# A change to a kernel

A Trainium2 kernel in Tile. Each change is traced through the code before it is run; then its result is given, and at the end why.

## The inputs

From the reference program:

~~~python
D_MODEL = 1024
BATCH = 1
SEQ = 256
DEPTH = 1
MIX_WIDTH = D_MODEL
MLA_WIDTH = MIX_WIDTH // 2
RET_WIDTH = MIX_WIDTH - MLA_WIDTH
MLA_HEADS = 4
MLA_NOPE_DIM = 128
MLA_ROPE_DIM = 64
MLA_QK_DIM = MLA_NOPE_DIM + MLA_ROPE_DIM
MLA_V_DIM = MLA_WIDTH // MLA_HEADS
MLA_Q_RANK = 256
MLA_KV_RANK = 128
Q_BLOCK = 128
RET_HEADS = 4
RET_HEAD_DIM = RET_WIDTH // RET_HEADS
RET_CHUNK = 128
MEM_TOKENS = 256
CROSS_HEADS = 4
CROSS_HEAD_DIM = D_MODEL // CROSS_HEADS
N_GROUPS = 4
EXPERTS_PER_GROUP = 8
N_EXPERTS = N_GROUPS * EXPERTS_PER_GROUP
TOP_K = 2
EXPERT_FF = 256
ROPE_BASE = 10000.0
EPS = 1e-6
NEG_INF = -1e30
IN_SPLITS = (MLA_Q_RANK, MLA_KV_RANK, MLA_ROPE_DIM, RET_WIDTH, RET_WIDTH, RET_WIDTH, RET_WIDTH)
IN_COLS = sum(IN_SPLITS)
DEPTH_2 = 2
HEAD_DIM = 64
FOX_HEADS = 8
FOX_WIDTH = FOX_HEADS * HEAD_DIM
POOL_GROUPS = 4
POOL_WINDOWS = (2, 4, 8, 16)
POOL_WIDTH = D_MODEL - FOX_WIDTH
POOL_GROUP_DIM = POOL_WIDTH // POOL_GROUPS
RWKV_HEADS = D_MODEL // HEAD_DIM
def setup_inputs(seed=0):
    out = dict(first_inputs(seed))
    for name, value in second_inputs(seed + 1).items():
        if name != "x":
            out[name + "_2"] = value
    return out
def setup_inputs(seed=0):
    import zlib
    import numpy as np
    out = dict(_drawn_inputs(seed))
    spreads = {}
    factors = {'mla_q_norm_g': 7.082,
     'mla_kv_norm_g': 8.0,
     'mla_q_qk_g': 8.0,
     'mla_k_qk_g': 8.0,
     'ret_gn_g': 13.815,
     'cross_norm_g': 8.0,
     'mem_norm_g': 4.01,
     'cross_q_qk_g': 4.271,
     'cross_k_qk_g': 4.673,
     'hy_f_bias_2': 21.808,
     'hy_q_gain_2': 118.944,
     'hy_k_gain_2': 123.4,
     'rw_k_k_2': 200.0,
     'rw_ln_b_2': 200.0,
     'moe_norm_g': 8.0,
     'router_b_group': 8.0,
     'router_b_expert': 8.0,
     'ffn_norm_2': 3.246,
     'hy_pool_scale_2': 33.063,
     'rw_w0_2': 3.654,
     'rw_w1_2': 8.0,
     'rw_w2_2': 8.0,
     'rw_a0_2': 2.776,
     'rw_a1_2': 3.354,
     'rw_a2_2': 3.321,
     'rw_k_a_2': 20.662,
     'rw_r_k_2': 2.979,
     'rw_ln_w_2': 44.842}
    for name, (base, spread) in spreads.items():
        noise = np.random.default_rng([zlib.crc32(name.encode()), seed]).standard_normal(out[name].shape)
        drawn = base * np.exp(spread * noise) if base else spread * noise
        out[name] = __import__('jax').numpy.asarray(drawn.astype(out[name].dtype))
    for name, factor in factors.items():
        out[name] = (out[name] * factor).astype(out[name].dtype)
    return out
~~~

## The kernel

This version passes the check below. Parts that the changes do not touch are left out, as marked.

~~~python
import math
from contextlib import ExitStack
import numpy as np
import concourse.bass as bass
import concourse.tile as tile
from concourse import mybir
F32 = mybir.dt.float32
F32R = mybir.dt.float32r
I32 = mybir.dt.int32
AF = mybir.ActivationFunctionType
ALU = mybir.AluOpType
AX = mybir.AxisListType
PSUM = bass.MemoryType.PSUM
P = 128
D = 1024
T = 256
NEG = -1e30
EPS = 1e-6
NRAW = 5
CW = 1024
def make_consts():
    c = {}
# ... lines 23 to 27 left out
    c["invf"] = np.tile(np.concatenate(inv)[None, :], (P, 1)).astype(f32)
# ... lines 29 to 36 left out
    c["iota"] = np.tile(np.concatenate([np.arange(32), 4 - np.arange(4), 8 - np.arange(8)])[None, :], (P, 1)).astype(f32)
# ... lines 38 to 40 left out
    tt = np.arange(T)
# ... lines 42 to 65 left out
class Feat:
    def __init__(self, b, nk, tag, bufs):
        self.h = []
        for k in range(0, nk, 4):
            n = min(4, nk - k)
            self.h.append(
                [
                    b.pp.tile([P, n * T], F32R, tag=f"{tag}{s}", bufs=bufs, name=b.nm(tag)).rearrange("p (k c) -> p k c", k=n)
                    for s in range(2)
                ]
            )
    def k(self, k, lo=0, hi=T):
        return [self.h[k // 4][s][:, k % 4, lo:hi] for s in range(2)]
    def blk(self, k, n, lo=0, hi=T):
        return [self.h[k // 4][s][:, k % 4 : k % 4 + n, lo:hi] for s in range(2)]
class FeatView:
    def __init__(self, f, k0):
        self.f, self.k0 = f, k0
    def k(self, k, lo=0, hi=T):
        return self.f.k(self.k0 + k, lo, hi)
class Block:
    def __init__(self, ctx, tc, I, C, out, dbg=None, phases="ABCDEFG"):
        self.ctx, self.tc, self.nc, self.I, self.C, self.out = ctx, tc, tc.nc, I, C, out
        self.dbg = dbg or {}
        e = ctx.enter_context
        self.cp = e(tc.tile_pool(name="cp", bufs=1))
        self.wp = e(tc.tile_pool(name="wp", bufs=1))
        self.ap = e(tc.tile_pool(name="ap", bufs=1))
        self.small = e(tc.tile_pool(name="small", bufs=1))
        self.pa = e(tc.tile_pool(name="pa", bufs=4, space=PSUM))
        self.pb = e(tc.tile_pool(name="pb", bufs=4, space=PSUM))
# ... lines 97 to 100 left out
        if "A" in phases or "B" in phases:
            with tc.tile_pool(name="pM", bufs=1) as self.pm:
                if "A" in phases:
                    with tc.tile_pool(name="pA", bufs=1) as self.pp:
                        x = self.phase_a(x, "B" in phases)
                    self.dump("xA", x)
                if "B" in phases:
                    with tc.tile_pool(name="pB", bufs=1) as self.pp:
# ... lines 109 to 112 left out
        if "C" in phases:
            with tc.tile_pool(name="pC", bufs=1) as self.pp:
                x = self.phase_c(x)
            self.dump("xC", x)
        for l, (a, b) in enumerate(("DE", "FG")):
            if a in phases:
                with tc.tile_pool(name="p" + a, bufs=1) as self.pp:
                    x = (self.phase_d, self.phase_f)[l](x)
                self.dump("x" + a, x)
            if b in phases:
                with tc.tile_pool(name="p" + b, bufs=1) as self.pp:
                    x = self.ffn(x, l)
                self.dump("x" + b, x)
        if out is not None:
            ov = out[0].rearrange("(t p) d -> p t d", p=P)
            for t in range(2):
                for c in range(2):
                    self.nc.sync.dma_start(ov[:, t, c * 512 : (c + 1) * 512], x[:, t, c * 512 : (c + 1) * 512])
    def nm(self, s="t"):
        self.n += 1
        return f"{s}_{self.n}"
    def t(self, shape, tag, bufs=1, dt=F32):
        pool = self.small if shape[-1] * (shape[1] if len(shape) > 2 else 1) <= 32 else self.pp
        return pool.tile(list(shape), dt, tag=tag, bufs=bufs, name=self.nm(tag))
    def s2(self, n, p=P):
        return self.pp.tile([P, 512], F32, tag="s2", bufs=self.n2, name=self.nm("s2"))[:p, :n]
    def s4(self, n, p=P):
        return self.pp.tile([P, 1024], F32, tag="s4", bufs=self.n4, name=self.nm("s4"))[:p, :n]
    def psa(self, w=512):
        return self.pa.tile([P, 512], F32, tag="acc", name=self.nm("acc"))[:, :w]
    def psb(self, w=512, p=P):
        return self.pb.tile([P, 512], F32, tag="ps", name=self.nm("ps"))[:p, :w]
    def dump(self, name, ap):
        if name in self.dbg:
            self.nc.sync.dma_start(self.dbg[name], ap)
    def dump_tm(self, name, ap, dst=None):
        if name in self.dbg:
            self.nc.sync.dma_start(self.dbg[name].rearrange("(t p) n -> p t n", p=P), ap)
    def mm(self, out, lhsT, rhs, start, stop):
        self.nc.tensor.matmul(out, lhsT, rhs, start=start, stop=stop, skip_group_check=True)
    def mm3(self, out, a, b, start, stop):
        self.mm(out, a[0], b[0], start, False)
        self.mm(out, a[0], b[1], False, False)
        self.mm(out, a[1], b[0], False, stop)
    def tr(self, out, in_):
        k = in_.shape[0]
        self.nc.tensor.transpose(out, in_, self.ident[:k, :k])
    def act(self, out, in_, func=AF.Copy, **kw):
        self.nc.scalar.activation(out, in_, func, **kw)
    def tt(self, out, a, b, op):
        self.nc.vector.tensor_tensor(out, a, b, op)
    def stt(self, out, a, s, b, op0=ALU.mult, op1=ALU.mult):
        self.nc.vector.scalar_tensor_tensor(out, a, s, b, op0, op1)
    def ts(self, out, a, s1, s2=None, op0=ALU.mult, op1=None):
        if op1 is None:
            self.nc.vector.tensor_scalar(out, a, s1, None, op0)
        else:
            self.nc.vector.tensor_scalar(out, a, s1, s2, op0, op1)
    def rstd(self, ssq, scale, eps, bufs=2):
        n = ssq.shape[1]
        v = self.t([P, 16], "rs_v", 4)[:, :n]
        self.ts(v, ssq, scale, eps, ALU.mult, ALU.add)
        r = self.t([P, 16], "rs_r", 6)[:, :n]
        self.nc.gpsimd.tensor_tensor(r, v, self.mhalf[:, :n], ALU.pow)
        return r
    def split(self, src, tag="f", bufs=2):
        shape = list(src.shape)
        n = int(np.prod(shape[1:]))
        a = self.pp.tile([P, n], F32R, tag=tag + "1", bufs=bufs, name=self.nm(tag))
        b = self.pp.tile([P, n], F32R, tag=tag + "2", bufs=bufs, name=self.nm(tag))
        if len(shape) == 3:
            a = a.rearrange("p (a b) -> p a b", a=shape[1])
            b = b.rearrange("p (a b) -> p a b", a=shape[1])
        self.split_to(a, b, src)
        return a, b
    def split_to(self, a, b, src):
        self.nc.scalar.copy(a, src)
        self.tt(b, src, a.bitcast(F32), ALU.subtract)
    def vec_b(self, ap, n, tag="vb", bufs=1):
        v = self.pp.tile([P, n], F32, tag=tag, bufs=bufs, name=self.nm(tag))
        self.nc.gpsimd.dma_start(v, ap.partition_broadcast(P))
        return v
    def wchunk(self, w, k0, nk, c0, ncol):
        r = self.wp.tile([P, CW], F32, tag="w", bufs=NRAW, name=self.nm("w"))
        r = r[:, : nk * ncol].rearrange("p (k c) -> p k c", k=nk)
        self.nc.sync.dma_start(r, w[k0 * P : (k0 + nk) * P, c0 : c0 + ncol].rearrange("(k p) c -> p k c", p=P))
        return r
    def wsplit(self, r):
# ... lines 201 to 203 left out
        for k0 in range(0, nk, step):
            n = min(step, nk - k0)
            w = max(self.sw, ncol)
            ab = [
                self.pp.tile([P, w], F32R, tag=f"w{s}", bufs=self.nw, name=self.nm("ws"))[: r.shape[0], : n * ncol].rearrange("p (k c) -> p k c", k=n)
# ... lines 209 to 212 left out
        return out
    def lin_tm(self, f, w, c0, ncol, nk, evac):
        ps = [self.psa(ncol) for _ in range(2)]
        step = min(nk, CW // ncol)
        for k0 in range(0, nk, step):
            kk = min(step, nk - k0)
            w12 = self.wsplit(self.wchunk(w, k0, kk, c0, ncol))
            for k in range(kk):
                for t in range(2):
                    self.mm3(
                        ps[t],
                        f.k(k0 + k, t * P, (t + 1) * P),
                        w12[k],
                        k0 + k == 0,
                        k0 + k == nk - 1,
                    )
        for t in range(2):
            evac(t, ps[t])
    def consts(self):
        nc = self.nc
        self.k = {}
        for name in ("ident", "causal", "invf"):
            a = self.C[name]
            tl = self.cp.tile(list(a.shape), F32, name="c_" + name)
            nc.scalar.dma_start(tl, a)
            self.k[name] = tl
        self.ident = self.k["ident"]
        self.mhalf = self.cp.tile([P, 16], F32, name="mhalf")
        nc.vector.memset(self.mhalf, -0.5)
    def load_x(self):
        x = self.ap.tile([P, 2, D], F32, tag="x", bufs=1, name=self.nm("x"))
        self.nc.sync.dma_start(x, self.I["x"][0].rearrange("(t p) d -> p t d", p=P))
        return x
    def to_fm(self, src, nk, f, t, k0=0):
        for b in range(0, nk, 4):
            m = min(4, nk - b)
            ps = self.psb(m * P)
            for j in range(m):
                self.tr(ps[:, j * P : (j + 1) * P], src[:, (b + j) * P : (b + j + 1) * P])
            pv = ps.rearrange("p (k c) -> p k c", k=m)
            self.split_to(*f.blk(k0 + b, m, t * P, (t + 1) * P), pv)
    def new_f(self, nk=8, tag="f", bufs=None):
        return Feat(self, nk, tag, bufs or self.nf)
    def norm_fm(self, x, gain, n=D):
        gb = self.vec_b(gain, n)
        f = self.new_f(n // P)
        for t in range(2):
            sq = self.pp.tile([P, D], F32, tag="junk", bufs=1, name=self.nm("junk"))[:, :n]
            ss = self.t([P, 1], "ss", 4)
            self.act(sq, x[t], AF.Square, accum_out=ss)
            r = self.rstd(ss, 1.0 / n, EPS)
            xn = self.s4(n)
            self.stt(xn, x[t], r, gb)
            self.to_fm(xn, n // P, f, t)
        return f
    def ssq_heads(self, src, H, W):
        sq = (self.s2 if H * W <= 512 else self.s4)(H * W).rearrange("p (h w) -> p h w", h=H)
        self.act(sq, src, AF.Square)
        ss = self.t([P, 16], "ssh", 4)[:, :H]
        self.nc.vector.tensor_reduce(ss, sq, AX.X, ALU.add)
        return ss
# ... lines 274 to 284 left out
        kk = self.t([P, 2, n], "angk", 1)
        self.ts(kk, ang, 1.0 / (2 * math.pi))
        magic = 12582912.0
        self.ts(kk, kk, magic, op0=ALU.add)
        self.ts(kk, kk, magic, op0=ALU.subtract)
# ... lines 290 to 299 left out
        self.act(cos, ang, AF.Sin, scale=0.5)
# ... lines 301 to 303 left out
    def rope(self, out, x, t, half, H, off):
        c = self.cos[:, t, off : off + half].unsqueeze(1).broadcast_to([P, H, half])
        s = self.sin[:, t, off : off + half].unsqueeze(1).broadcast_to([P, H, half])
        m = self.s2(H * 2 * half).rearrange("p (h w) -> p h w", h=H)
        x1, x2 = x[:, :, :half], x[:, :, half:]
        self.tt(m[:, :, :half], x2, s, ALU.mult)
        self.tt(m[:, :, half:], x1, s, ALU.mult)
        o = self.s2(H * 2 * half).rearrange("p (h w) -> p h w", h=H)
        self.tt(o[:, :, :half], x1, c, ALU.mult)
        self.tt(o[:, :, half:], x2, c, ALU.mult)
        self.tt(out[:, :, :half], o[:, :, :half], m[:, :, :half], ALU.subtract)
        self.tt(out[:, :, half:], o[:, :, half:], m[:, :, half:], ALU.add)
    def softmax(self, ps, n, H, scale, diag=None):
        if diag is None:
            src = ps
# ... lines 319 to 327 left out
        nm = self.t([P, 8], "nmx", 4)[:, :H]
# ... lines 329 to 338 left out
    def phase_a(self, x, with_memory):
        nc, I = self.nc, self.I
        f = self.norm_fm([x[:, 0, :], x[:, 1, :]], I["attn_norm_g"][0])
        self.rope_tables()
        W = I["w_in"][0]
# ... lines 344 to 353 left out
        for t in range(2):
            ss = self.t([P, 2], "ss", 4)
            sq = self.pp.tile([P, D], F32, tag="junk", bufs=1, name=self.nm("junk"))
# ... lines 357 to 364 left out
        kT = self.t([P, 4, T], "rkT", 1)
        def rope_fm(dst):
            def go(t, ps):
                r = self.s2(512).rearrange("p (h n) -> p h n", h=4)
                self.rope(r, ps.rearrange("p (h w) -> p h w", h=4), t, 64, 4, 32)
                pt = self.psb(512)
                for h in range(4):
                    self.tr(pt[:, h * P : (h + 1) * P], r[:, h, :])
                self.act(dst[:, :, t * P : (t + 1) * P], pt.rearrange("p (h c) -> p h c", h=4))
            return go
# ... lines 375 to 385 left out
    def lin_res(self, f, w, x):
        y = x
        def res(c):
            def go(t, ps):
                self.tt(y[:, t, c * 512 : (c + 1) * 512], ps, x[:, t, c * 512 : (c + 1) * 512], ALU.add)
            return go
        for c in range(2):
            self.lin_tm(f, w, 512 * c, 512, 8, res(c))
        return y
    def mla(self, cb, fc, gq, gk):
        nc, I = self.nc, self.I
# ... lines 397 to 403 left out
        for t in range(2):
            pe = cb[:, t, 384:448]
            sq = self.pp.tile([P, D], F32, tag="junk", bufs=1, name=self.nm("junk"))
# ... lines 407 to 414 left out
        def put(dst, src, w, t, h0, H):
            ts_ = slice(t * P, (t + 1) * P)
            if w == P:
                ps = self.psb(H * P)
                for h in range(H):
                    self.tr(ps[:, h * P : (h + 1) * P], src[:, h, :P])
                self.act(dst[:, h0 : h0 + H, ts_], ps.rearrange("p (h c) -> p h c", h=H))
            else:
                ps = self.psb(P)
                self.tr(ps, src.rearrange("p h w -> p (h w)"))
                self.act(dst[:, h0 // 2, ts_], ps)
        def q_evac(h0):
            def go(t, ps):
                qv = ps.rearrange("p (h w) -> p h w", h=2)
                rq = self.rstd(self.ssq_heads(qv, 2, 192), 1.0 / 192, EPS)
                qn = self.s2(384).rearrange("p (h w) -> p h w", h=2)
                for h in range(2):
                    self.stt(qn[:, h, :], qv[:, h, :], rq[:, h : h + 1], gq)
                qr = self.s2(128).rearrange("p (h w) -> p h w", h=2)
                self.rope(qr, qn[:, :, 128:], t, 32, 2, 0)
                put(qTn, qn, P, t, h0, 2)
                put(qTr, qr, 64, t, h0, 2)
            return go
        def kv_evac(h0):
            def go(t, ps):
                kvv = ps.rearrange("p (h w) -> p h w", h=2)
                ssk = self.ssq_heads(kvv[:, :, :P], 2, P)
                self.act(v[:, h0 : h0 + 2, t, :], kvv[:, :, P:])
                ssk2 = self.t([P, 16], "ssh", 4)[:, :2]
                self.ts(ssk2, ssk, sps[t], op0=ALU.add)
                rk = self.rstd(ssk2, 1.0 / 192, EPS)
                kn = self.s2(256).rearrange("p (h w) -> p h w", h=2)
                for h in range(2):
                    self.stt(kn[:, h, :], kvv[:, h, :P], rk[:, h : h + 1], gk[:, :P])
                kr = self.s2(128).rearrange("p (h w) -> p h w", h=2)
                for h in range(2):
                    self.ts(kr[:, h, :], prs[t][:, 0, :], rk[:, h : h + 1])
                put(kTn, kn, P, t, h0, 2)
                put(kTr, kr, 64, t, h0, 2)
# ... lines 454 to 459 left out
        scale = 192.0 ** -0.5
# ... lines 461 to 488 left out
        return mix
    def retention(self, qT, kT, rv, rg, dm, gg, mix):
        dm = dm.rearrange("p (h c) -> p h c", h=4)
        s0 = self.t([P, 4, T], "pT0", 1)
# ... lines 493 to 498 left out
        ps = self.psb(512)
# ... lines 500 to 514 left out
    def head_norm_fm(self, dst, gain, c):
        def go(t, ps):
            pv = ps.rearrange("p (h w) -> p h w", h=2)
            r = self.rstd(self.ssq_heads(pv, 2, 256), 1.0 / 256, EPS)
            n = self.s2(512)
            for h in range(2):
                self.stt(n[:, h * 256 : (h + 1) * 256], pv[:, h, :], r[:, h : h + 1], gain)
            pt = self.psb(512)
            for j in range(4):
                self.tr(pt[:, j * P : (j + 1) * P], n[:, j * P : (j + 1) * P])
            self.act(dst[:, 4 * c : 4 * c + 4, t * P : (t + 1) * P], pt.rearrange("p (h c) -> p h c", h=4))
        return go
    def memory(self):
        nc, I = self.nc, self.I
# ... lines 529 to 533 left out
        self.ckT = self.pm.tile([P, 8, T], F32, name="ckT")
        self.cv = self.pm.tile([P, 2, D], F32, name="cv")
        W = I["cross_w_kv"][0]
# ... lines 537 to 541 left out
        nc, I = self.nc, self.I
# ... lines 543 to 571 left out
    def phase_c(self, x):
        nc, I = self.nc, self.I
        NB = 9
        ones, strict, iota = (self.pp.tile([P, n], F32, name="c_" + k) for k, n in (("ones", P), ("strict", P), ("iota", 44)))
        for tl, k in ((ones, "ones"), (strict, "strict"), (iota, "iota")):
            nc.gpsimd.dma_start(tl, self.C[k])
        bb = self.pp.tile([P, 36], F32, name="rb")
        nc.gpsimd.dma_start(bb[:, :4], I["router_b_group"][0].partition_broadcast(P))
        nc.gpsimd.dma_start(bb[:, 4:], I["router_b_expert"][0].partition_broadcast(P))
        wr = self.pp.tile([P, 8, 36], F32, name="wr")
# ... lines 582 to 585 left out
        def load(i):
# ... lines 587 to 590 left out
            w = self.pp.tile([P, 4, 512], F32, tag="we", bufs=NB, name=self.nm("we"))
# ... lines 592 to 601 left out
        hm = [self.pp.tile([P, D], F32, name=f"hm{t}") for t in range(2)]
        lg = self.pp.tile([P, 2, 36], F32, name="lg")
        for t in range(2):
            sq = self.pp.tile([P, D], F32, tag="junk", bufs=1, name=self.nm("junk"))
# ... lines 606 to 619 left out
        A, G = self.route(lg, bb, iota)
        pos = self.pp.tile([P, 2, 32], F32, name="pos")
        over = self.pp.tile([P, 2, 32], F32, name="over")
# ... lines 623 to 634 left out
        mx = self.pp.tile([P, 1], F32, name="mxc")
        nc.vector.tensor_reduce(mx, cnt, AX.X, ALU.max)
        mxi = self.pp.tile([P, 1], I32, name="mxi")
        nc.vector.tensor_copy(mxi, mx)
        Pm = [self.pp.tile([P, D], F32, name=f"Pm{t}") for t in range(2)]
        PG = [self.pp.tile([P, D], F32, name=f"PG{t}") for t in range(2)]
# ... lines 641 to 694 left out
    def overflow(self, x, hm, over, wg, wu, wd):
        nc = self.nc
        with self.tc.tile_pool(name="pO", bufs=1) as po:
            hT = po.tile([P, 8, T], F32, name="ohT")
# ... lines 699 to 704 left out
            with self.tc.For_i(0, 32) as e:
                es = bass.ds(e, 1)
                col = po.tile([P, 2], F32, name=self.nm("ocol"))
# ... lines 708 to 710 left out
                for b in range(2):
                    fs = slice(b * P, (b + 1) * P)
                    w = [po.tile([P, 8, P], F32, tag="ow", name=self.nm("ow"), bufs=2) for _ in range(2)]
                    for wt, src in zip(w, (wg, wu)):
                        nc.sync.dma_start(wt, src[es, :, fs].rearrange("e (k p) f -> p (e k) f", p=P))
                    dn = po.tile([P, D], F32, tag="od", name=self.nm("od"))
# ... lines 717 to 721 left out
                    h = po.tile([P, T], F32, tag="oh", name=self.nm("oh"))
# ... lines 723 to 731 left out
    def route(self, lg, bb, iota):
        nc = self.nc
        tl = lambda n, *s: self.pp.tile([P, *s], F32, name=n)
        red = nc.vector.tensor_reduce
        b2 = lambda ap, n: ap.unsqueeze(2).broadcast_to([P, 2, n])
        def first_max(v, n, off, nm_):
            mx, oh = tl(nm_ + "m", 2), tl(nm_ + "o", 2, n)
            red(mx, v, AX.X, ALU.max)
            self.tt(oh, v, b2(mx, n), ALU.is_equal)
            self.tt(oh, oh, iota[:, off : off + n].unsqueeze(1).broadcast_to([P, 2, n]), ALU.mult)
            red(mx, oh, AX.X, ALU.max)
            self.tt(oh, oh, b2(mx, n), ALU.is_equal)
            return oh
        def softmax(v, n, nm_):
            mx, e, sm = tl(nm_ + "x", 2), tl(nm_ + "e", 2, n), tl(nm_ + "s", 2)
            red(mx, v, AX.X, ALU.max)
            self.tt(e, v, b2(mx, n), ALU.subtract)
            self.act(e, e, AF.Exp)
            red(sm, e, AX.X, ALU.add)
            nc.vector.reciprocal(sm, sm)
            self.tt(e, e, b2(sm, n), ALU.mult)
            return e
# ... lines 754 to 788 left out
        A, G = tl("A", 2, 32), tl("G", 2, 32)
        for src, dst in ((o1, A), (w, G)):
# ... lines 791 to 798 left out
    def lin_fm(self, f, w, c0, ncol, nk, evac):
        for j in range(0, ncol, 256):
            ps = self.psb(512)
            for k0 in range(0, nk, 4):
                kk = min(4, nk - k0)
                w12 = self.wsplit(self.wchunk(w, k0, kk, c0 + j, 256))
                self.fm_acc(ps, w12, f, k0, kk, nk)
            evac(j // 256, ps)
    def fm_acc(self, ps, w12, f, k0, kk, nk):
        for k in range(kk):
            for b in range(2):
                self.mm3(
                    ps[:, b * T : (b + 1) * T],
                    [w[:, b * P : (b + 1) * P] for w in w12[k]],
                    f.k(k0 + k),
                    k0 + k == 0 and b == 0,
                    k0 + k == nk - 1,
                )
    def phase_d(self, x):
        nc, I = self.nc, self.I
        I = {k[:-2]: v for k, v in I.items() if k.endswith("_2")}
# ... lines 820 to 834 left out
        W = I["hy_w_in"][0]
        qT = self.t([P, 4, T], "qT", 1)
        kT = self.t([P, 4, T], "kT", 1)
        def head_evac(dst, g):
            def go(t, ps):
                pv = ps.rearrange("p (h w) -> p h w", h=8)
                r = self.rstd(self.ssq_heads(pv, 8, 64), 1.0 / 64, EPS)
                n = self.s2(512)
                nv = n.rearrange("p (h w) -> p h w", h=8)
                self.tt(nv, pv, r.unsqueeze(2).broadcast_to([P, 8, 64]), ALU.mult)
                self.tt(nv, nv, g.unsqueeze(1).broadcast_to([P, 8, 64]), ALU.mult)
                pt = self.psb(512)
                for j in range(4):
                    self.tr(pt[:, j * P : (j + 1) * P], n[:, j * P : (j + 1) * P])
                self.act(dst[:, :, t * P : (t + 1) * P], pt.rearrange("p (h c) -> p h c", h=4))
            return go
        lf = self.t([P, 2, 8], "lf", 1)
        def f_evac(t, ps):
            z = self.t([P, 8], "fz", 2)
            self.tt(z, ps, fb, ALU.add)
            e = self.t([P, 8], "fe", 2)
            self.act(e, z, AF.Abs)
            self.act(e, e, AF.Exp, scale=-1.0)
            self.act(e, e, AF.Ln, bias=1.0)
            self.stt(lf[:, t, :], z, 0.0, e, ALU.min, ALU.subtract)
# ... lines 860 to 867 left out
        sg = self.t([P, 4, T], "sg", 1)
# ... lines 869 to 873 left out
        for t in range(2):
            n = P * (t + 1)
            H = 4 // (t + 1)
# ... lines 877 to 927 left out
    def phase_f(self, x):
        nc = self.nc
        I = {k[3:-2]: v[0] for k, v in self.I.items() if k.startswith("rw_")}
        self.n2, self.n4, self.nf, self.nw, self.sw = 5, 2, 3, 3, 512
        c_ = {}
        for n in ("cum", "gmask", "sel"):
            c_[n] = self.pp.tile(list(self.C[n].shape), F32, name="c_" + n)
            nc.gpsimd.dma_start(c_[n], self.C[n])
        k8 = lambda w=2048: self.pp.tile([P, 2080], F32, tag="k8", bufs=8, name=self.nm("k8"))[:, :w]
        tm = lambda: k8().rearrange("p (t d) -> p t d", t=2)
        k4 = lambda n: self.pp.tile([P, D], F32, tag="k4", bufs=11, name=self.nm(n))
        k32 = lambda n: k4(n).rearrange("p (a b) -> p a b", a=32)
        fmt = lambda: k8().rearrange("p (i c t) -> p i c t", i=8, c=4)
        mr = self.s2(P, 48)
        nc.gpsimd.dma_start(mr, I["mu"].rearrange("i (k p) -> (i k) p", p=P))
        pm = self.psb(48)
        self.tr(pm, mr)
# ... lines 945 to 948 left out
        def columns(names):
            r = self.s2(P, 8 * len(names))
            for n, name in enumerate(names):
                v = I[name] if len(I[name].shape) == 1 else I[name].rearrange("h c -> (h c)")
                nc.gpsimd.dma_start(r[8 * n : 8 * n + 8], v.rearrange("(k p) -> k p", p=P))
            pc = self.psb(8 * len(names))
            self.tr(pc, r)
            o = self.pp.tile([P, 8 * len(names)], F32, name="cols")
            nc.vector.tensor_copy(o, pc)
            return [o[:, 8 * n : 8 * n + 8] for n in range(len(names))]
        a0c, kkc, kac, rkc = columns(("a0", "k_k", "k_a", "r_k"))
        hF = k8(8 * 257).rearrange("p (k c) -> p k c", k=8)
        nc.vector.memset(hF[:, :, 0:1], 0.0)
        gb = self.vec_b(self.I["mix_norm_2"][1], D, "s4", self.n4)
        for t in range(2):
# ... lines 964 to 973 left out
        def mix(i):
            f = self.new_f()
            for b in (0, 4):
                xm = self.s4(D).rearrange("p (k c) -> p k c", k=4)
                for k in range(4):
                    c = i * 8 + b + k
                    self.act(xm[:, k, :], hF[:, b + k, 1:], AF.Copy, scale=mu1[:, c : c + 1])
                    self.stt(xm[:, k, :], hF[:, b + k, :T], mu[:, c : c + 1], xm[:, k, :], ALU.mult, ALU.add)
                self.split_to(*f.blk(b, 4), xm)
            return f
        def rows(ap, n, extra=None):
            r = self.wp.tile([P, CW], F32, tag="w", bufs=NRAW, name=self.nm("w"))
            nc.sync.dma_start(r[:n], ap)
            m = n
            if extra is not None:
                nc.sync.dma_start(r[n : n + 1], extra.unsqueeze(0))
                m = n + 1
            return self.wsplit(r[:m].rearrange("p (k c) -> p k c", k=2))
        def small_split(n, tag="lo", bufs=1):
            return [self.pp.tile([P, T], F32R, tag=f"{tag}{s}", bufs=2 if tag == "lg" else 1, name=self.nm(tag))[:n] for s in range(2)]
        def low_rank(f, w1, func, n):
            ps = self.psb(T, 64)
            w12 = self.wsplit(self.wchunk(w1, 0, 8, 0, 64))
            for k in range(8):
                self.mm3(ps, w12[k], f.k(k), k == 0, k == 7)
            u = self.s2(T, n)
            if n > 64:
                nc.vector.memset(u[64:n], 1.0)
            self.act(u[:64], ps, func)
            us = small_split(n)
            self.split_to(us[0], us[1], u)
            return us
        us = low_rank(mix(1), I["w1"], AF.Tanh, 65)
        ws = rows(I["w2"], 64, I["w0"])
        sg = tm()
        for t in range(2):
            for c in range(2):
                po = self.psb(512)
                self.mm3(po, [q[:, t * P : (t + 1) * P] for q in us], ws[c], True, True)
                self.act(sg[:, t, c * 512 : c * 512 + 512], po, AF.Sigmoid)
        us = low_rank(mix(4), I["a1"], AF.Copy, 64)
        ws = rows(I["a2"], 64)
        av = fmt()
        for i in range(0, 8, 2):
            po = self.psb(512)
            for b in range(2):
                j = i + b
# ... lines 1021 to 1030 left out
        gs_ = []
        for b, n in ((0, P), (1, 32)):
# ... lines 1033 to 1035 left out
            self.split_to(us[0], us[1], u)
            gs_.append(us)
        ep = k8(2080).rearrange("p (i c j) -> p i c j", i=8, c=4)
        em = k8(2080).rearrange("p (i c j) -> p i c j", i=8, c=4)
        for t in range(2):
            for i in range(0, 8, 2):
                pc = self.psb(260)
                for b in range(2):
                    self.mm(pc[:, b * 130 : b * 130 + 130], sg[:, t, (i + b) * P : (i + b + 1) * P], c_["cum"], True, True)
                pv = pc.rearrange("p (b c j) -> p b c j", b=2, c=2)
                for d, sc in ((ep, 1.0), (em, -1.0)):
                    for b in range(2):
                        self.act(d[:, i + b, 2 * t : 2 * t + 2, :], pv[:, b], AF.Exp, scale=sc)
        Dc = self.pp.tile([P, 8, 3], F32, name="Dc")
        self.tt(Dc, ep[:, :, 0:3, 64], em[:, :, 1:4, 0], ALU.mult)
        def fl(ap):
            return ap.rearrange("p i c t -> p (i c) t")
        def p3(ps):
            return ps.rearrange("p (n t) -> p n t", t=64)
        ar = [None, fmt()]
        def r_evac(j, ps):
            sl = slice(2 * j, 2 * j + 2)
            self.tt(fl(ar[1][:, sl]), p3(ps), fl(ep[:, sl, :, 1:65]), ALU.mult)
        self.lin_fm(mix(0), I["w_r"], 0, D, 8, r_evac)
        kkF, kT = fmt(), fmt()
        bT = kkF
        sel = c_["sel"]
        pss = self.psb(T, 16)
        pbo = self.psb(T, 16)
        def k_evac(j, ps):
# ... lines 1066 to 1076 left out
            for b in range(2):
                i = 2 * j + b
                bs = slice(b * T, (b + 1) * T)
                f2 = lambda ap: ap[:, i].rearrange("p c t -> p (c t)")
                self.stt(bo[:, bs], f2(ar[1]), rkc[:, i : i + 1], f2(kT), ALU.mult, ALU.mult)
                self.mm(pbo, sel[:, 16 * i : 16 * i + 16], bo[:, bs], i == 0, i == 7)
        self.lin_fm(mix(2), I["w_k"], 0, D, 8, k_evac)
        ar[0] = fmt()
        selT = self.s4(D, 16)
        nc.gpsimd.dma_start(selT, self.C["selT"])
        nr = self.pp.tile([16, T], F32, name="nr")
        self.act(nr, pss, AF.Sqrt)
        self.ts(nr, nr, 1e-12, op0=ALU.max)
        nc.vector.reciprocal(nr, nr)
        for j in range(4):
            sl = slice(2 * j, 2 * j + 2)
            pn = self.psb(512)
            for b in range(2):
                self.mm(pn[:, b * T : (b + 1) * T], selT[:, (2 * j + b) * P : (2 * j + b + 1) * P], nr, True, True)
            kk = fl(kkF[:, sl])
            self.tt(kk, kk, p3(pn), ALU.mult)
            self.stt(fl(ar[0][:, sl]), kk, -1.0, fl(ep[:, sl, :, 0:64]), ALU.mult, ALU.mult)
            self.tt(kk, kk, fl(av[:, sl]), ALU.mult)
            self.tt(kk, kk, fl(em[:, sl, :, 1:65]), ALU.mult)
        bo16 = self.pp.tile([16, T], F32, name="bo16")
        nc.vector.tensor_copy(bo16, pbo)
        bon = self.pp.tile([P, 2, 16], F32, name="bon")
# ... lines 1104 to 1106 left out
        nc.vector.tensor_copy(bon, pt.rearrange("p (t h) -> p t h", t=2))
        fv = mix(3)
        G = [k8().rearrange("p (h x) -> p h x", h=16) for _ in range(4)]
        Lc = k32("Lc")
        Lo = k32("Lo")
        Ks = lambda q: slice(64 * q, 64 * q + 64)
        Us = lambda q: slice(64 - 64 * q, 128 - 64 * q)
        gm = c_["gmask"]
        for hh in range(2):
            rh = slice(64 * hh, 64 * hh + 64)
            pl = self.psb(512).rearrange("p (n s) -> p n s", n=16)
            for p in range(2):
                for q in range(2):
                    c = 2 * p + q
                    for i0 in (0, 4):
                        ps = self.psb(512).rearrange("p (n x) -> p n x", n=4)
                        for i in range(i0, i0 + 4):
                            for rows_, lhs in ((Us(q), bT), (Ks(q), kT)):
                                for x_ in range(2):
                                    self.mm(ps[rows_, i - i0, 64 * x_ : 64 * x_ + 64], lhs[rh, i, c, :], ar[x_][rh, i, c, :], True, True)
                        u0 = Us(q).start
                        h0 = 2 * i0 + hh
                        for b in range(2):
                            r = slice(u0 + 32 * b, u0 + 32 * b + 32)
# ... lines 1131 to 1133 left out
                    for i in range(8):
                        r = slice(Us(q).start + 32, Us(q).start + 64)
                        self.mm(pl[r, 8 * p + i, :], ar[0][rh, i, c, 32:64], bT[rh, i, c, 0:32], True, True)
            for q in range(2):
                r = slice(Us(q).start + 32, Us(q).start + 64)
                for p in range(2):
                    self.act(Lo[r, 16 * p + hh : 16 * p + 16 : 2, :], pl[r, 8 * p : 8 * p + 8, :])
        BK = [k4("BK") for c in range(3)]
        for c in range(3):
            for i0 in (0, 4):
                ps = self.psb(512)
                for i in range(i0, i0 + 4):
                    for rows_, src in ((Us(c % 2), bT), (Ks(c % 2), kT)):
                        self.mm(ps[rows_, (i - i0) * P : (i - i0 + 1) * P], src[:, i, c, :], self.ident, True, True)
                self.act(BK[c][:, i0 * P : (i0 + 4) * P], ps)
# ... lines 1149 to 1157 left out
        XC = k32("XC")
        YC = k32("YC")
        nc.vector.transpose(XC.rearrange("p n t -> p t n"), Xl)
        nc.vector.transpose(YC.rearrange("p n s -> p s n"), Xl.rearrange("p t s -> p s t"))
        X = k8().rearrange("p (n t) -> p n t", n=32)
        P1 = Ll
        for q in range(2):
            b0 = slice(Us(q).start, Us(q).start + 32)
            b1 = slice(Us(q).start + 32, Us(q).start + 64)
            nc.gpsimd.memset(X[b1, :, 0:32], 0.0)
            self.act(X[b0, :, 0:32], XC[b0])
            self.act(X[b1, :, 32:64], XC[b1])
            for lhs, rk_, rhs, dst in ((Lo, b1, XC, P1[b0]), (YC, b0, P1, X[b0, :, 32:64])):
                for n0 in (0, 16):
                    ps = self.psb(512).rearrange("p (n s) -> p n s", n=16)
                    for n in range(16):
                        self.mm(ps[b0, n, :], lhs[rk_, n0 + n, :], rhs[rk_, n0 + n, :], True, True)
                    nc.vector.tensor_copy(dst[:, n0 : n0 + 16, :], ps[b0])
        UV = [k4("UV") for c in range(4)]
        for c in range(4):
            nc.gpsimd.memset(UV[c][Us(c % 2)], 0.0)
        def v_evac(c):
            def go(t, ps):
                for q in range(2):
                    self.act(UV[2 * t + q][Ks(q), c * 512 : c * 512 + 512], ps[Ks(q)])
            return go
        for c in range(2):
            self.lin_tm(fv, I["w_v"], c * 512, 512, 8, v_evac(c))
        gt = tm()
        gss = [rows(I["g2"][b * P : b * P + n, :], n) for b, n in ((0, P), (1, 32))]
        for t in range(2):
            for c in range(2):
                po = self.psb(512)
                for b in range(2):
                    self.mm3(po, [q[:, t * P : (t + 1) * P] for q in gs_[b]], gss[b][c], b == 0, b == 1)
                self.act(gt[:, t, c * 512 : c * 512 + 512], po)
        Rp = [k4("R") for q in range(2)]
        for q in range(2):
            nc.gpsimd.memset(Rp[q][Ks(q)], 0.0)
        Sc = self.pp.tile([P, 8, 64], F32, name="Sc")
        S = None
        o = self.new_f()
        for p in range(2):
            ys = [self.psa(512) for _ in range(2)]
            for q in range(2):
                c = 2 * p + q
                for hb in range(2):
                    cs = lambda h: slice((h - 8 * hb) * 64, (h - 8 * hb) * 64 + 64)
                    hs_ = lambda h: slice(h * 64, h * 64 + 64)
                    hs = range(8 * hb, 8 * hb + 8)
                    cc = slice(hb * 512, hb * 512 + 512)
                    def with_state(out, x_, last):
                        for i in range(4 * hb, 4 * hb + 4):
                            self.mm(out[:, (i - 4 * hb) * P : (i - 4 * hb + 1) * P], ar[x_][:, i, c, :], S[:, i, :], False, last and i == 4 * hb + 3)
                    pr = self.psb(512)
                    for h in hs:
                        self.mm(pr[Us(q), cs(h)], G[c][:, h, 0:64], UV[c][:, hs_(h)], h == 8 * hb, c == 0)
                    if c:
                        with_state(pr[Us(q)], 0, True)
# ... lines 1217 to 1226 left out
                if c < 3:
# ... lines 1228 to 1236 left out
                    S = k4("S").rearrange("p (i v) -> p i v", i=8)
                    nc.gpsimd.memset(S[0:64, :, 64:128], 0.0)
                    nc.gpsimd.memset(S[64:128, :, 0:64], 0.0)
                    self.act(S[0:64, :, 0:64], Sc[0:64])
                    self.act(S[64:128, :, 64:128], Sc[64:128])
            h8 = lambda ap: ap.rearrange("p (h c) -> p h c", h=8)
            for hb in range(2):
                sl = slice(hb * 512, (hb + 1) * 512)
                lnw = self.vec_b(I["ln_w"][sl], 512, "s2", self.n2)
                lnb = self.vec_b(I["ln_b"][sl], 512, "s2", self.n2)
                z = self.group_norm(ys[hb], 8, 64, 64e-5)
                self.tt(z, z, lnw, ALU.mult)
# ... lines 1249 to 1263 left out
    def ffn(self, x, l):
        nc, I = self.nc, self.I
        wg, wu, wd = (I[f"ffn_w_{n}_2"][l] for n in ("gate", "up", "down"))
        f = self.norm_fm([x[:, 0, :], x[:, 1, :]], I["ffn_norm_2"][l])
        F = wg.shape[1]
# ... lines 1269 to 1295 left out
        return x
    def group_norm(self, ps, H, W, eps):
        nc = self.nc
        st = self.t([P, 8, 6], "gst", 2)[:, :H, :]
        mv = self.t([P, 8, 2], "gmv", 2)[:, :H, :]
        for h in range(H):
            nc.vector.bn_stats(st[:, h, :], ps[:, h * W : (h + 1) * W])
        for h in range(H):
            nc.vector.bn_aggr(mv[:, h, :], st[:, h, :])
        r = self.rstd(mv[:, :, 1], 1.0, eps)
        y = self.s2(512)
        for h in range(H):
            sl = slice(h * W, (h + 1) * W)
            self.ts(y[:, sl], ps[:, sl], mv[:, h, 0:1], r[:, h : h + 1], ALU.subtract, ALU.mult)
        return y
_INS = """x mem positions attn_norm_g w_in mla_q_norm_g mla_w_uq mla_kv_norm_g mla_w_ukv mla_q_qk_g mla_k_qk_g
# ... lines 1312 to 1316 left out
def kernel(**inputs):
# ... lines 1318 to 1320 left out
    arrays, I, C = {}, {}, {}
    for name in _INS:
        a = np.ascontiguousarray(inputs[name])
        arrays[f"in_{name}_dram"] = a
        I[name] = nc.dram_tensor(f"in_{name}_dram", a.shape, mybir.dt.from_np(a.dtype), kind="ExternalInput").ap()
    for name, a in make_consts().items():
        arrays[f"c_{name}_dram"] = a
        C[name] = nc.dram_tensor(f"c_{name}_dram", a.shape, mybir.dt.from_np(a.dtype), kind="ExternalInput").ap()
    out = nc.dram_tensor("out_0_dram", (1, T, D), F32, kind="ExternalOutput").ap()
# ... lines 1330 to 1335 left out
~~~

## The check

Each version is built for the chip and then run in the instruction-level simulator with its race detector on. The run must end, and the outputs must be finite and agree with the reference within bounds. A version can fail by a data race, a semaphore race, a deadlock, NaN or inf, wrong values, a read of memory that it has not written, or a refusal by the build. The simulator fills memory that was never written with NaN and refuses most reads of bytes that still belong to an earlier tile. Tile gives a tile its slot at its first write; tiles of one tag take their slots in the order in which the code first writes them, while other ready work may be reordered; a deadlock over slots is found when the kernel is built. The race detector takes semaphore waits and drains, with what follows from them, as order. Queue order serves between TensorE's matmuls and transposes, except in the row-tile case below; on another engine it does not order a compute instruction's write after an earlier compute instruction's read, whatever the distance. It also counts as data races, when nothing orders them, two engines on one PSUM bank and 32-partition quadrant, reads included; two matmuls from different row tiles of one tiling mode into one bank and quadrant; and two Pool instructions in which different Q7 cores both read or both write the same 16 partitions, the cores being counted from each operand's start partition. A wait on an engine's compute instruction covers its earlier compute instructions. Most reads of SBUF or PSUM bytes last written under another tensor's name are refused, padding included.

## Change 1, to the kernel above

~~~diff
--- before.py
+++ after.py
@@ -933,11 +933,11 @@
         for n in ("cum", "gmask", "sel"):
             c_[n] = self.pp.tile(list(self.C[n].shape), F32, name="c_" + n)
             nc.gpsimd.dma_start(c_[n], self.C[n])
-        k8 = lambda w=2048: self.pp.tile([P, 2080], F32, tag="k8", bufs=8, name=self.nm("k8"))[:, :w]
-        tm = lambda: k8().rearrange("p (t d) -> p t d", t=2)
-        k4 = lambda n: self.pp.tile([P, D], F32, tag="k4", bufs=11, name=self.nm(n))
+        k8 = lambda slot, w=2048: self.pp.tile([P, 2080], F32, tag=f"k8{slot}", bufs=1, name=self.nm("k8"))[:, :w]
+        tm = lambda slot: k8(slot).rearrange("p (t d) -> p t d", t=2)
+        k4 = lambda n, tag="k4", bufs=5: self.pp.tile([P, D], F32, tag=tag, bufs=bufs, name=self.nm(n))
         k32 = lambda n: k4(n).rearrange("p (a b) -> p a b", a=32)
-        fmt = lambda: k8().rearrange("p (i c t) -> p i c t", i=8, c=4)
+        fmt = lambda slot: k8(slot).rearrange("p (i c t) -> p i c t", i=8, c=4)
         mr = self.s2(P, 48)
         nc.gpsimd.dma_start(mr, I["mu"].rearrange("i (k p) -> (i k) p", p=P))
         pm = self.psb(48)
@@ -957,7 +957,7 @@
             nc.vector.tensor_copy(o, pc)
             return [o[:, 8 * n : 8 * n + 8] for n in range(len(names))]
         a0c, kkc, kac, rkc = columns(("a0", "k_k", "k_a", "r_k"))
-        hF = k8(8 * 257).rearrange("p (k c) -> p k c", k=8)
+        hF = k8(0, 8 * 257).rearrange("p (k c) -> p k c", k=8)
         nc.vector.memset(hF[:, :, 0:1], 0.0)
         gb = self.vec_b(self.I["mix_norm_2"][1], D, "s4", self.n4)
         for t in range(2):
@@ -1005,7 +1005,7 @@
             return us
         us = low_rank(mix(1), I["w1"], AF.Tanh, 65)
         ws = rows(I["w2"], 64, I["w0"])
-        sg = tm()
+        sg = tm(1)
         for t in range(2):
             for c in range(2):
                 po = self.psb(512)
@@ -1013,7 +1013,7 @@
                 self.act(sg[:, t, c * 512 : c * 512 + 512], po, AF.Sigmoid)
         us = low_rank(mix(4), I["a1"], AF.Copy, 64)
         ws = rows(I["a2"], 64)
-        av = fmt()
+        av = fmt(2)
         for i in range(0, 8, 2):
             po = self.psb(512)
             for b in range(2):
@@ -1035,8 +1035,8 @@
             us = small_split(n, "lg")
             self.split_to(us[0], us[1], u)
             gs_.append(us)
-        ep = k8(2080).rearrange("p (i c j) -> p i c j", i=8, c=4)
-        em = k8(2080).rearrange("p (i c j) -> p i c j", i=8, c=4)
+        ep = k8(3, 2080).rearrange("p (i c j) -> p i c j", i=8, c=4)
+        em = k8(4, 2080).rearrange("p (i c j) -> p i c j", i=8, c=4)
         for t in range(2):
             for i in range(0, 8, 2):
                 pc = self.psb(260)
@@ -1044,20 +1044,20 @@
                     self.mm(pc[:, b * 130 : b * 130 + 130], sg[:, t, (i + b) * P : (i + b + 1) * P], c_["cum"], True, True)
                 pv = pc.rearrange("p (b c j) -> p b c j", b=2, c=2)
                 for d, sc in ((ep, 1.0), (em, -1.0)):
-                    for b in range(2):
-                        self.act(d[:, i + b, 2 * t : 2 * t + 2, :], pv[:, b], AF.Exp, scale=sc)
+                    self.act(d[:, i : i + 2, 2 * t : 2 * t + 2, :], pv, AF.Exp, scale=sc)
         Dc = self.pp.tile([P, 8, 3], F32, name="Dc")
         self.tt(Dc, ep[:, :, 0:3, 64], em[:, :, 1:4, 0], ALU.mult)
         def fl(ap):
             return ap.rearrange("p i c t -> p (i c) t")
         def p3(ps):
             return ps.rearrange("p (n t) -> p n t", t=64)
-        ar = [None, fmt()]
+        ar = self.pp.tile([P, 4096], F32, name="ar").rearrange("p (i c x t) -> p i c x t", i=8, c=4, x=2)
+        arx = lambda x_, sl: ar[:, sl, :, x_, :].rearrange("p i c t -> p (i c) t")
         def r_evac(j, ps):
             sl = slice(2 * j, 2 * j + 2)
-            self.tt(fl(ar[1][:, sl]), p3(ps), fl(ep[:, sl, :, 1:65]), ALU.mult)
+            self.tt(arx(1, sl), p3(ps), fl(ep[:, sl, :, 1:65]), ALU.mult)
         self.lin_fm(mix(0), I["w_r"], 0, D, 8, r_evac)
-        kkF, kT = fmt(), fmt()
+        kkF, kT = fmt(5), fmt(1)
         bT = kkF
         sel = c_["sel"]
         pss = self.psb(T, 16)
@@ -1077,11 +1077,9 @@
             for b in range(2):
                 i = 2 * j + b
                 bs = slice(b * T, (b + 1) * T)
-                f2 = lambda ap: ap[:, i].rearrange("p c t -> p (c t)")
-                self.stt(bo[:, bs], f2(ar[1]), rkc[:, i : i + 1], f2(kT), ALU.mult, ALU.mult)
+                self.stt(p3(bo[:, bs]), ar[:, i, :, 1, :], rkc[:, i : i + 1], kT[:, i], ALU.mult, ALU.mult)
                 self.mm(pbo, sel[:, 16 * i : 16 * i + 16], bo[:, bs], i == 0, i == 7)
         self.lin_fm(mix(2), I["w_k"], 0, D, 8, k_evac)
-        ar[0] = fmt()
         selT = self.s4(D, 16)
         nc.gpsimd.dma_start(selT, self.C["selT"])
         nr = self.pp.tile([16, T], F32, name="nr")
@@ -1095,7 +1093,7 @@
                 self.mm(pn[:, b * T : (b + 1) * T], selT[:, (2 * j + b) * P : (2 * j + b + 1) * P], nr, True, True)
             kk = fl(kkF[:, sl])
             self.tt(kk, kk, p3(pn), ALU.mult)
-            self.stt(fl(ar[0][:, sl]), kk, -1.0, fl(ep[:, sl, :, 0:64]), ALU.mult, ALU.mult)
+            self.stt(arx(0, sl), kk, -1.0, fl(ep[:, sl, :, 0:64]), ALU.mult, ALU.mult)
             self.tt(kk, kk, fl(av[:, sl]), ALU.mult)
             self.tt(kk, kk, fl(em[:, sl, :, 1:65]), ALU.mult)
         bo16 = self.pp.tile([16, T], F32, name="bo16")
@@ -1106,7 +1104,7 @@
             self.tr(pt[:, 16 * t : 16 * t + 16], bo16[:, t * P : (t + 1) * P])
         nc.vector.tensor_copy(bon, pt.rearrange("p (t h) -> p t h", t=2))
         fv = mix(3)
-        G = [k8().rearrange("p (h x) -> p h x", h=16) for _ in range(4)]
+        G = [k8(s).rearrange("p (h x) -> p h x", h=16) for s in (2, 3, 4, 0)]
         Lc = k32("Lc")
         Lo = k32("Lo")
         Ks = lambda q: slice(64 * q, 64 * q + 64)
@@ -1122,8 +1120,7 @@
                         ps = self.psb(512).rearrange("p (n x) -> p n x", n=4)
                         for i in range(i0, i0 + 4):
                             for rows_, lhs in ((Us(q), bT), (Ks(q), kT)):
-                                for x_ in range(2):
-                                    self.mm(ps[rows_, i - i0, 64 * x_ : 64 * x_ + 64], lhs[rh, i, c, :], ar[x_][rh, i, c, :], True, True)
+                                self.mm(ps[rows_, i - i0, :], lhs[rh, i, c, :], ar[rh, i, c, :, :].rearrange("p x t -> p (x t)"), True, True)
                         u0 = Us(q).start
                         h0 = 2 * i0 + hh
                         for b in range(2):
@@ -1133,19 +1130,21 @@
                         self.tt(G[c][:, h0 : h0 + 7 : 2, :], ps, m, ALU.mult)
                     for i in range(8):
                         r = slice(Us(q).start + 32, Us(q).start + 64)
-                        self.mm(pl[r, 8 * p + i, :], ar[0][rh, i, c, 32:64], bT[rh, i, c, 0:32], True, True)
+                        self.mm(pl[r, 8 * p + i, :], ar[rh, i, c, 0, 32:64], bT[rh, i, c, 0:32], True, True)
             for q in range(2):
                 r = slice(Us(q).start + 32, Us(q).start + 64)
                 for p in range(2):
                     self.act(Lo[r, 16 * p + hh : 16 * p + 16 : 2, :], pl[r, 8 * p : 8 * p + 8, :])
-        BK = [k4("BK") for c in range(3)]
-        for c in range(3):
-            for i0 in (0, 4):
-                ps = self.psb(512)
-                for i in range(i0, i0 + 4):
-                    for rows_, src in ((Us(c % 2), bT), (Ks(c % 2), kT)):
-                        self.mm(ps[rows_, (i - i0) * P : (i - i0 + 1) * P], src[:, i, c, :], self.ident, True, True)
-                self.act(BK[c][:, i0 * P : (i0 + 4) * P], ps)
+        UV = [k4("UV", "uv", 4) for c in range(4)]
+        for c in range(4):
+            nc.gpsimd.memset(UV[c][Us(c % 2)], 0.0)
+        def v_evac(c):
+            def go(t, ps):
+                for q in range(2):
+                    self.act(UV[2 * t + q][Ks(q), c * 512 : c * 512 + 512], ps[Ks(q)])
+            return go
+        for c in range(2):
+            self.lin_tm(fv, I["w_v"], c * 512, 512, 8, v_evac(c))
         Ll = k32("Ll")
         nc.vector.transpose(Ll, Lc.rearrange("p n t -> p t n"))
         Xl = k32("Xl")
@@ -1159,7 +1158,7 @@
         YC = k32("YC")
         nc.vector.transpose(XC.rearrange("p n t -> p t n"), Xl)
         nc.vector.transpose(YC.rearrange("p n s -> p s n"), Xl.rearrange("p t s -> p s t"))
-        X = k8().rearrange("p (n t) -> p n t", n=32)
+        X = k8(6).rearrange("p (n t) -> p n t", n=32)
         P1 = Ll
         for q in range(2):
             b0 = slice(Us(q).start, Us(q).start + 32)
@@ -1173,32 +1172,24 @@
                     for n in range(16):
                         self.mm(ps[b0, n, :], lhs[rk_, n0 + n, :], rhs[rk_, n0 + n, :], True, True)
                     nc.vector.tensor_copy(dst[:, n0 : n0 + 16, :], ps[b0])
-        UV = [k4("UV") for c in range(4)]
-        for c in range(4):
-            nc.gpsimd.memset(UV[c][Us(c % 2)], 0.0)
-        def v_evac(c):
-            def go(t, ps):
-                for q in range(2):
-                    self.act(UV[2 * t + q][Ks(q), c * 512 : c * 512 + 512], ps[Ks(q)])
-            return go
-        for c in range(2):
-            self.lin_tm(fv, I["w_v"], c * 512, 512, 8, v_evac(c))
-        gt = tm()
-        gss = [rows(I["g2"][b * P : b * P + n, :], n) for b, n in ((0, P), (1, 32))]
-        for t in range(2):
-            for c in range(2):
-                po = self.psb(512)
-                for b in range(2):
-                    self.mm3(po, [q[:, t * P : (t + 1) * P] for q in gs_[b]], gss[b][c], b == 0, b == 1)
-                self.act(gt[:, t, c * 512 : c * 512 + 512], po)
+        BK = [k4("BK") for c in range(3)]
+        for c in range(3):
+            for i0 in (0, 4):
+                ps = self.psb(512)
+                for i in range(i0, i0 + 4):
+                    for rows_, src in ((Us(c % 2), bT), (Ks(c % 2), kT)):
+                        self.mm(ps[rows_, (i - i0) * P : (i - i0 + 1) * P], src[:, i, c, :], self.ident, True, True)
+                self.act(BK[c][:, i0 * P : (i0 + 4) * P], ps)
         Rp = [k4("R") for q in range(2)]
         for q in range(2):
             nc.gpsimd.memset(Rp[q][Ks(q)], 0.0)
         Sc = self.pp.tile([P, 8, 64], F32, name="Sc")
         S = None
         o = self.new_f()
+        yss = []
         for p in range(2):
             ys = [self.psa(512) for _ in range(2)]
+            yss.append(ys)
             for q in range(2):
                 c = 2 * p + q
                 for hb in range(2):
@@ -1208,7 +1199,7 @@
                     cc = slice(hb * 512, hb * 512 + 512)
                     def with_state(out, x_, last):
                         for i in range(4 * hb, 4 * hb + 4):
-                            self.mm(out[:, (i - 4 * hb) * P : (i - 4 * hb + 1) * P], ar[x_][:, i, c, :], S[:, i, :], False, last and i == 4 * hb + 3)
+                            self.mm(out[:, (i - 4 * hb) * P : (i - 4 * hb + 1) * P], ar[:, i, c, x_, :], S[:, i, :], False, last and i == 4 * hb + 3)
                     pr = self.psb(512)
                     for h in hs:
                         self.mm(pr[Us(q), cs(h)], G[c][:, h, 0:64], UV[c][:, hs_(h)], h == 8 * hb, c == 0)
@@ -1239,12 +1230,21 @@
                     nc.gpsimd.memset(S[64:128, :, 0:64], 0.0)
                     self.act(S[0:64, :, 0:64], Sc[0:64])
                     self.act(S[64:128, :, 64:128], Sc[64:128])
-            h8 = lambda ap: ap.rearrange("p (h c) -> p h c", h=8)
+        gt = tm(5)
+        gss = [rows(I["g2"][b * P : b * P + n, :], n) for b, n in ((0, P), (1, 32))]
+        for t in range(2):
+            for c in range(2):
+                po = self.psb(512)
+                for b in range(2):
+                    self.mm3(po, [q[:, t * P : (t + 1) * P] for q in gs_[b]], gss[b][c], b == 0, b == 1)
+                self.act(gt[:, t, c * 512 : c * 512 + 512], po)
+        h8 = lambda ap: ap.rearrange("p (h c) -> p h c", h=8)
+        for p in range(2):
             for hb in range(2):
                 sl = slice(hb * 512, (hb + 1) * 512)
                 lnw = self.vec_b(I["ln_w"][sl], 512, "s2", self.n2)
                 lnb = self.vec_b(I["ln_b"][sl], 512, "s2", self.n2)
-                z = self.group_norm(ys[hb], 8, 64, 64e-5)
+                z = self.group_norm(yss[p][hb], 8, 64, 64e-5)
                 self.tt(z, z, lnw, ALU.mult)
                 self.tt(z, z, lnb, ALU.add)
                 bv = self.s2(512)
~~~

### Trace

1. Hunks in order.
- `k8`, `tm`, `fmt` take a slot: tags `k80`.. `k86`, one buffer each, in place of tag `k8` with 8. `k4` goes from 11 buffers to 5, plus tag `uv` with 4.
- hF slot 0, sg 1, av 2, ep 3, em 4.
- The Exp loop: two ACTIVATEs become one over `pv`.
- `ar` becomes one [P,4096] tile laid out (i c x t); `arx` is the strided view.
- kkF slot 5, kT slot 1. The `bo` product takes 3-D views.
- G takes slots 2, 3, 4, 0.
- The G matmuls merge the x_ loop into one of 128 columns.
- UV and its projection move ahead of `Ll`; BK moves after the X loop; X takes slot 6.
- `yss` keeps both pairs of acc tiles. gt (slot 5) and the group norms move after the recurrence.

2. Space. Old k8 and k4: 8·8320 + 11·4096 = 66560 + 45056 = 111616 B per partition. New: 7·8320 + 5·4096 + 4·4096 + 16384 = 58240 + 20480 + 16384 + 16384 = 111488 B. That is 128 B less, so space closes.

3. Do the fixed slots hand over after the last read? Slot 1: sg is last read by the `c_["cum"]` matmuls, and kT is written in `k_evac`, later. Slots 2, 3, 4 and 0: av, ep and em have their last printed reads in the `for j in range(4)` loop and the `Dc` line, and hF in `fv = mix(3)`; G is first written after these. Hidden lines could read them too. In the old code hF, av, ep, em, ar[1], kkF, kT and ar[0] (in sg's place) filled all eight buffers when G needed four more. The last four are still read by the G matmuls, so the first four had to be released for G. Slot 5: the last printed read of kkF is as bT in the BK matmuls; gt is written after the recurrence. The old X and gt could only have taken the buffers of kkF and kT, so no hidden recurrence line reads bT. This closes.

4. The merged Exp. Output `d[:, i : i + 2, 2 * t : 2 * t + 2, :]` has steps 260, 65, 1 and counts 2, 2, 65. The input `pv` is 260 contiguous fp32 in one bank. For i=0, t=0 element (b,c,j) reads column 130b+65c+j, which the matmul for b wrote at `b * 130`. For i=6, t=1 the output is i 6..7, c 2..3. Partition plus three free dims fits the four-dim operand layout that the Trainium skill gives on its SBUF page. Both matmuls precede the read by dependency. Closed.

5. The new `ar`: 8·4·2·64 = 4096. `arx(1, sl)` at j=0 has steps i 512, c 128, t 1, and 512 = 4·128, so (i c) merges to 8 with step 128. `p3(ps)` is [P,8,64] and `fl(ep[:, sl, :, 1:65])` merges since 260 = 4·65. j=3 covers i 6..7. `r_evac` writes all of x=1 before `k_evac` reads `ar[:, i, :, 1, :]`, [P,4,64], against `kT[:, i]` [P,4,64] and `p3(bo[:, bs])` [P,4,64]. Part of `k_evac` is left out, including the making of bo; the 256-column slice of bo is the old one. x=0 is written for j=0..3 before the first G matmul. Every column has a writer under the name ar. Closed.

6. Merged G matmul. `ar[rh, i, c, :, :]` flattens to 128 contiguous columns, x=0 then x=1: columns 0..63 and 64..127, where the old pair put them. Output `ps[rows_, i - i0, :]` is 128 wide; four of them make 512 fp32, one bank. start is True on each. A later start clears bits of the quadrant but no data, and nothing accumulates here. hh=0 uses rows 0..63, hh=1 rows 64..127: do two row tiles meet in one bank? `pl` is a fresh tile per hh, and a `ps` tile is released only after the `self.tt(G[c]...)` read, which the next writer must wait on. For c=0, c=2 and c=3 the output halves are Us(q) and Ks(q), disjoint quadrants. Closed.

7. k4 with five buffers. First writes: Lc, Lo, Ll, Xl, XC fill five. YC needs one; Lc's last printed read is `nc.vector.transpose(Ll, Lc...)`. The lines between Xl and XC are left out, yet they precede YC. Is YC's write ordered after that DVE read? YC reads Xl, produced after Ll, and that read-after-write wait covers the earlier transpose if Xl is produced on DVE; if elsewhere, its producer waited on Ll, which the same transpose wrote. The X loop then reads Lo, XC, YC and P1 for the last time, so BK 0..2 and Rp 0..1 take five buffers. Nothing that BK waits on lies behind BK.

8. S is the sixth. At c=0 S does not exist: `if c:` guards `with_state`. S is made after the c=0 state work; BK[0] is for chunk 0, so its buffer frees there. c=1 gives BK[1] or the first S, c=2 BK[2] or the second S, and c=3 makes none. The state lines are left out; three BKs for c<3 match this. S is fully written: two memsets and two ACTIVATEs cover four quarters. The Pool memsets start at partitions 0 and 64 on disjoint partitions and wait for the buffer's old users. Closed as far as printed.

9. UV. Tag `uv` has four buffers for four tiles. memset fills Us(c%2), `v_evac` fills Ks(q), together 128 partitions, for t=0 (UV 0, 1) and t=1 (UV 2, 3). fv was made by `mix(3)` earlier. X in slot 6 has all four quarters written per q. Closed.

10. acc PSUM. w_v takes two acc tiles per c, released by `v_evac`. Then p=0 takes two and p=1 two: four held, `bufs=4`. The gt section uses only `psb`; output projection comes later, after the group norms release. Were hidden tail lines to use `psa` inside the p loop, the first iteration would find one free at most, that of `yss[0][0]` after its group norm. The printed part uses s2, and the old code already held acc tiles there; the transposes elsewhere use `psb`. Closed on the printed lines.

11. gt's weights. `gss` makes both rows before use: two chunks of 512 each, four tiles if wsplit steps by one, against `nw` = 3. wsplit is partly left out. On that reading the fourth waits for `gss[0][0]`, read by t=0,c=0 and t=1,c=0. The t=0,c=1 bank gets its first write from `gss[0][1]`, then t=1,c=0 has all inputs ready, so the fourth is freed by reordering that keeps first-write order; it needs three psb banks and four exist. At the new place every recurrence psb tile has its own reader ahead, and pss and pbo are long read. No new cycle.

12. Tail. `yss[p][hb]` gives the right accumulator; p and hb are loop names again, and `h8` is defined before. lnw, lnb, z and bv cycle through five s2 buffers per iteration as consecutive hb trips did. DVE reads acc banks after their last matmul by dependency, while gt's PE writes are in other banks. gs_ tiles have their own `lg` buffers, two deep. Closed.

13. Weighing. No certain fault was found. The riskiest access is S in the five-buffer k4 tag, closed by the BK[c] buffer freed chunk by chunk; next is the four held acc banks, closed by `bufs=4`. What remains is in left-out lines. The forecast is a pass.

Verdict before the run: it passes the check (chance of passing: 88 in 100).

### Result

The version passed the check.

## Why change 1 passed

A near version deadlocked:

~~~text
DeadlockException: Deadlock detected!
Tile k8_1664_8283 (needed by I-8284, InstMemset from kernel.py::1166) is waiting for a slot of tag 'k8' of pool 'pF' (bufs=6); all of that tag's slots are held by k8_1479_7272, k8_1480_7273, k8_1557_7713, k8_1558_7714, k8_1559_7715, k8_1560_7716.
Tile w_1789_9196 (needed by I-9197, InstDMACopy from kernel.py::198) is waiting for a slot of tag 'w' of pool 'wp' (bufs=5); all of that tag's slots are held by w_1720_8864, w_1767_9104, w_1772_9126, w_1777_9148, w_1782_9170.
[cut]
~~~

From that version to this one (the hunks that bear on the fault; 6 others are left out):

~~~diff
--- before.py
+++ after.py
@@ -934,9 +934,9 @@
             c_[n] = self.pp.tile(list(self.C[n].shape), F32, name="c_" + n)
             nc.gpsimd.dma_start(c_[n], self.C[n])
-        k8 = lambda w=2048: self.pp.tile([P, 2080], F32, tag="k8", bufs=6, name=self.nm("k8"))[:, :w]
-        tm = lambda: k8().rearrange("p (t d) -> p t d", t=2)
-        k4 = lambda n: self.pp.tile([P, D], F32, tag="k4", bufs=11, name=self.nm(n))
+        k8 = lambda slot, w=2048: self.pp.tile([P, 2080], F32, tag=f"k8{slot}", bufs=1, name=self.nm("k8"))[:, :w]
+        tm = lambda slot: k8(slot).rearrange("p (t d) -> p t d", t=2)
+        k4 = lambda n, tag="k4", bufs=5: self.pp.tile([P, D], F32, tag=tag, bufs=bufs, name=self.nm(n))
         k32 = lambda n: k4(n).rearrange("p (a b) -> p a b", a=32)
-        fmt = lambda: k8().rearrange("p (i c t) -> p i c t", i=8, c=4)
+        fmt = lambda slot: k8(slot).rearrange("p (i c t) -> p i c t", i=8, c=4)
         mr = self.s2(P, 48)
         nc.gpsimd.dma_start(mr, I["mu"].rearrange("i (k p) -> (i k) p", p=P))
@@ -1058,5 +1058,5 @@
             self.tt(arx(1, sl), p3(ps), fl(ep[:, sl, :, 1:65]), ALU.mult)
         self.lin_fm(mix(0), I["w_r"], 0, D, 8, r_evac)
-        kkF, kT = fmt(), fmt()
+        kkF, kT = fmt(5), fmt(1)
         bT = kkF
         sel = c_["sel"]
@@ -1105,5 +1105,5 @@
         nc.vector.tensor_copy(bon, pt.rearrange("p (t h) -> p t h", t=2))
         fv = mix(3)
-        G = [k8().rearrange("p (h x) -> p h x", h=16) for _ in range(4)]
+        G = [k8(s).rearrange("p (h x) -> p h x", h=16) for s in (2, 3, 4, 0)]
         Lc = k32("Lc")
         Lo = k32("Lo")
@@ -1159,5 +1159,5 @@
         nc.vector.transpose(XC.rearrange("p n t -> p t n"), Xl)
         nc.vector.transpose(YC.rearrange("p n s -> p s n"), Xl.rearrange("p t s -> p s t"))
-        X = k8().rearrange("p (n t) -> p n t", n=32)
+        X = k8(6).rearrange("p (n t) -> p n t", n=32)
         P1 = Ll
         for q in range(2):
~~~

The tightest place is X, since this change moves BK behind the X loop. The BK matmuls read `(Us(c % 2), bT), (Ks(c % 2), kT)`, so kkF and kT stay live while X is written. G's four tiles also stay live until the recurrence. That makes 2 + 4 + 1 = 7 tiles. `X = k8(6)` gives X a slot of its own, beside kkF in 5, kT in 1 and G in 2, 3, 4, 0.

The near version had one tag with `bufs=6`. Its message says k8_1664 (needed by I-8284, InstMemset) waits while k8_1479, k8_1480 and k8_1557 to k8_1560 hold all slots: by the runs of their numbers a pair and a group of four, kkF, kT and the four G. Line 1166 of the near version, counted from its last printed hunk, is `nc.gpsimd.memset(X[b1, :, 0:32], 0.0)`. BK would release the first two, but it stands behind the X loop, as printed for this version; the near version's BK lines are not shown. Four `ps` tiles of the X loop are copied into X and can fill all four `psb` buffers before BK's first `ps` tile gets one; no printed message line shows this part. The 'w' line is likely a consequence; no run separates them. Tile found this while building, so no program existed.

The rule is from the check's text and the message: a tag's live tiles cannot exceed its slots. In the kernel before the change, `bufs=8` and BK ahead of X protected X: kkF and kT were free to give up their buffers.

On a chip. No chip run of this version is shown, and a pass in the simulator leaves that open.

The trace in hindsight. The forecast was right. Step 3 decided most of it: its hand-over of slots 0, 1, 2, 3, 4 and 5 agrees with the code. It did not count that X now meets live kkF and kT, so seven slots are needed; step 9 only notes "X in slot 6", and step 13 ranks S and the acc banks above it. The sums of step 2 recount to 111616 and 111488.

Steps 3, 5, 7, 8, 10 and 11 rested partly on left-out lines, step 11 also on a reading of wsplit. The pass settles for the build that S finds a k4 slot, that four acc tiles suffice, and that gss does not deadlock.

To carry over. When a block that holds the last read of some tiles is moved behind the first write of another tile, recount the live tiles at that write against the slots of their tag. Here kkF, kT, four G and X need seven.
